# A change to a kernel

A Trainium2 kernel in raw Bass. Each change is traced through the code before it is run; then its result is given, and at the end why.

## The inputs

From the reference program:

~~~python
D_MODEL = 1024
BATCH = 1
SEQ = 512
DEPTH = 2
DEC_BATCH = 8
DEC_SEQ = 4
PAST_LEN = 4096
PAGE_SIZE = 128
N_A_LAYERS = DEPTH // 2
N_B_LAYERS = DEPTH - N_A_LAYERS
CONV_WIDTH = 31
D_FF = 4 * D_MODEL
N_HEADS = 8
QK_NOPE_DIM = 128
QK_ROPE_DIM = 64
V_HEAD_DIM = 128
Q_LORA = 768
KV_LORA = 256
ROPE_BASE = 10000.0
Q_BLOCK = 128
RMS_EPS = 1e-6
LN_EPS = 1e-5
ATTN_SCALE = (QK_NOPE_DIM + QK_ROPE_DIM) ** -0.5
kernel_name = 'yoco_conformer_conv_mla_decoder_step'
_drawn_inputs = setup_inputs
def setup_inputs(seed: int = 0) -> dict:
    key = jax.random.key(seed)
    ks = iter(jax.random.split(key, 40))
    f32 = jnp.float32
    n_pages = PAST_LEN // PAGE_SIZE
    n_used = DEC_BATCH * n_pages
    n_phys = (n_used * 5) // 4
    def nrm(shape, scale):
        return jax.random.normal(next(ks), shape, f32) * scale
    def gain(shape):
        return 1.0 + nrm(shape, 0.05)
    na, nbl = N_A_LAYERS, N_B_LAYERS
    d = D_MODEL
    page_table = jax.random.permutation(next(ks), n_phys)[:n_used].reshape(DEC_BATCH, n_pages).astype(jnp.int32)
    return {
        'x_prompt': nrm((BATCH, SEQ, d), 1.0),
        'x_sample': nrm((DEC_BATCH, DEC_SEQ, d), 1.0),
        'state_conv': nrm((na, DEC_BATCH, CONV_WIDTH - 1, d), 0.5),
        'cache_ckv': nrm((n_phys, PAGE_SIZE, KV_LORA), 1.0),
        'cache_kpe': nrm((n_phys, PAGE_SIZE, QK_ROPE_DIM), 1.0),
        'page_table': page_table,
        'g_mix': gain((DEPTH, d)),
        'g_ffn': gain((DEPTH, d)),
        'w_up': nrm((DEPTH, d, D_FF), d ** -0.5),
        'w_down': nrm((DEPTH, D_FF, d), 0.5 * D_FF ** -0.5),
        'w_pw1': nrm((na, d, 2 * d), d ** -0.5),
        'b_pw1': nrm((na, 2 * d), 0.02),
        'w_dw': nrm((na, CONV_WIDTH, d), CONV_WIDTH ** -0.5),
        'b_dw': nrm((na, d), 0.02),
        'g_cln': gain((na, d)),
        'b_cln': nrm((na, d), 0.02),
        'w_pw2': nrm((na, d, d), d ** -0.5),
        'b_pw2': nrm((na, d), 0.02),
        'g_kv_in': gain((d,)),
        'w_dkv': nrm((d, KV_LORA), d ** -0.5),
        'g_ckv': gain((KV_LORA,)),
        'w_kr': nrm((d, QK_ROPE_DIM), d ** -0.5),
        'w_uk': nrm((KV_LORA, N_HEADS, QK_NOPE_DIM), KV_LORA ** -0.5),
        'w_uv': nrm((KV_LORA, N_HEADS, V_HEAD_DIM), KV_LORA ** -0.5),
        'w_dq': nrm((nbl, d, Q_LORA), d ** -0.5),
        'g_q': gain((nbl, Q_LORA)),
        'w_uq': nrm((nbl, Q_LORA, N_HEADS * QK_NOPE_DIM), Q_LORA ** -0.5),
        'w_qr': nrm((nbl, Q_LORA, N_HEADS * QK_ROPE_DIM), Q_LORA ** -0.5),
        'w_o': nrm((nbl, N_HEADS * V_HEAD_DIM, d), (N_HEADS * V_HEAD_DIM) ** -0.5),
        'g_final': gain((d,)),
    }
def setup_inputs(seed=0):
    import zlib
    import numpy as np
    out = dict(_drawn_inputs(seed))
    spreads = {}
    factors = {'cache_ckv': 2.77,
     'cache_kpe': 5.254,
     'b_pw1': 2.716,
     'b_cln': 4.382,
     'b_pw2': 2.711,
     'g_q': 8.0}
    for name, (base, spread) in spreads.items():
        noise = np.random.default_rng([zlib.crc32(name.encode()), seed]).standard_normal(out[name].shape)
        drawn = base * np.exp(spread * noise) if base else spread * noise
        out[name] = __import__('jax').numpy.asarray(drawn.astype(out[name].dtype))
    for name, factor in factors.items():
        out[name] = (out[name] * factor).astype(out[name].dtype)
    return out
~~~

## The kernel

This version passes the check below. Parts that the changes do not touch are left out, as marked.

~~~python
from contextlib import ExitStack
import concourse.bass as bass
import numpy as np
from concourse import mybir
F32 = mybir.dt.float32
F32R = mybir.dt.float32r
I32 = mybir.dt.int32
ALU = mybir.AluOpType
ACT = mybir.ActivationFunctionType
AX = mybir.AxisListType
P = 128
D = 1024
DC = D // P
NP = 512
NB, NT = 8, 4
NS = NB * NT
T = NP + NS
HALF = T // 2
KH = DC // 2
# ... lines 20 to 22 left out
FB = FF // D
PAIRS = (FB - 1) * DC // 2
TAPS = 31
HIST = TAPS - 1
SB = 32
GROUPS = P // SB
PE_TAPS = 28
# ... lines 30 to 36 stand in the diff
QC, KC = QL // P, KL // P
PAST, PAGE = 4096, 128
PAGES = PAST // PAGE
RPC = 8
CK = P * RPC
CPS = PAST // CK
# ... lines 43 to 45 left out
SETS = 4
SK = CK // 2
NSC = NCH // 2
SPB = CPS // 2
# ... lines 50 to 55 left out
VEC, at = {}, 0
# ... lines 57 to 62 left out
CON, at = {}, 0
# ... lines 64 to 68 left out
    def __init__(self, eng, sem, lag=0, n=0):
        self.eng, self.sem, self.n = eng, sem, n - lag
# ... lines 71 to 78 left out
    units, blocks = [], []
    def block(name, n, k, cols, dmas=1):
# ... lines 81 to 127 left out
        x.after = None if held[x.place] is None else max(held[x.place:x.place + wide])
# ... lines 129 to 140 left out
def decoder_program(nc, xT, hist, vecs, cons, rope_tab, rows0, page_table, cache_ckv, cache_kpe, w_pw1, w_pw2, w_up, w_down,
                    w_dkv, w_kr, w_dq, w_uq, w_qr, w_uk, w_ukT, w_uv, w_o,
                    o_y, o_convp, o_convs, o_ckv, o_kpe):
    units, blocks = plan()
# ... lines 145 to 157 left out
    with ExitStack() as ctx:
        def sb(name, shape, dt=F32, to=ctx):
            return to.enter_context(nc.sbuf_tensor(name, shape, dt))
        def sem(name):
            return ctx.enter_context(nc.semaphore(name))
# ... lines 163 to 165 left out
        wh, wl = sb("wh", [P, 2, D], F32R), sb("wl", [P, 2, D], F32R)
        t0, t1 = sb("t0", [P, T]), sb("t1", [P, T])
        sq = sb("sq", [P, 2, T])
        acc = sb("acc", [P, T])
        rstd = sb("rstd", [P, T])
        vec, con = sb("vec", [P, NVEC]), sb("con", [P, NCON])
        qs = sb("qs", [P, KC + 2, NB, NS])
        eps = sb("eps", [P, 3])
# ... lines 174 to 178 left out
        ps = ctx.enter_context(nc.psum_tensor("ps", [P, 8, 512], F32))
        first_half = ExitStack()
        xh = sb("xh", [P, DC, T], F32R, first_half)
# ... lines 182 to 184 left out
        xl = sb("xl", [P, DC, T], F32R, first_half)
# ... lines 186 to 199 left out
        mean, acc2 = sb("mean", [P, T], F32, conv_mem), sb("acc2", [P, T], F32, conv_mem)
        invd = sb("invd", [P, P], F32, conv_mem)
        sm, var, rs = sb("sm", [P, 5, 2], F32, conv_mem), sb("var", [P, 5], F32, conv_mem), sb("rs", [P, 5], F32, conv_mem)
# ... lines 203 to 245 left out
        yo = sb("yo", [P, DC, T], F32, last_mem)
        last_mem.close()
        s_vec, s_con, s_hist, s_idx, s_att = (sem(n) for n in ("s_vec", "s_con", "s_hist", "s_idx", "s_att"))
        s_x = [sem(f"s_x{i}") for i in range(4)]
        w_in = [sem("w_in0"), sem("w_in1")]
        w_hi, w_lo = sem("w_hi"), sem("w_lo")
        mm, freed = sem("mm"), sem("freed")
        src, hi, lo = sem("src"), sem("hi"), sem("lo")
        t_in, t_sum, t_hi, t_lo = sem("t_in"), sem("t_sum"), sem("t_hi"), sem("t_lo")
        w_sum_dve, w_sum_pool = sem("w_sum_dve"), sem("w_sum_pool")
        u_copy, u_first, u_read = sem("u_copy"), sem("u_first"), sem("u_read")
        sq_src, sq_out, sq_used = sem("sq_src"), sem("sq_out"), sem("sq_used")
        sum_mm, root, recip = sem("sum_mm"), sem("root"), sem("recip")
        setup = sem("setup")
        dve_at, act_at, pool_at = sem("dve_at"), sem("act_at"), sem("pool_at")
        gate_in, gate = sem("gate_in"), sem("gate")
        u_out = sem("u_out")
        diag_out, conv_mm, conv_used = sem("diag_out"), sem("conv_mm"), sem("conv_used")
        part_act, part_dve, fold_mm = sem("part_act"), sem("part_dve"), sem("fold_mm")
        half_sum, half_mm, mean_out = sem("half_sum"), sem("half_mm"), sem("mean_out")
        stat_in, mean_mm, small_mm, var_out, rs_out, rs_mm = (
            sem(n) for n in ("stat_in", "mean_mm", "small_mm", "var_out", "rs_out", "rs_mm"))
        y_in = sem("y_in")
# ... lines 269 to 280 left out
        ko_mm, ko_out = sem("ko_mm"), sem("ko_out")
        n_mm, n_max, n_exp, n_pt, n_out = (sem(n) for n in ("n_mm", "n_max", "n_exp", "n_pt", "n_out"))
        zeros = sem("zeros")
        e_in, e_diff, e_exp, e_wn, e_fold, e_mm, e_out = (
# ... lines 285 to 290 stand in the diff
        ident4 = con[:, CON["ident4"]:CON["ident4"] + SB]
        ident32 = ident4[0:NS, :]
        def V(name, c=0):
            return vec[:, VEC[name] + c:VEC[name] + c + 1]
# ... lines 295 to 298 left out
            return nat[:, m - 2, :] if 2 <= m < CB - 1 else (nat0, nat1, nat6)[min(m, 2)][:, :]
        def rotaries(j):
            m = j % CB
            return kp[:, m - 2, :] if 2 <= m < CB - 1 else (kp0, kp1, kp6)[min(m, 2)][:, :]
# ... lines 303 to 311 stand in the diff
            return ps[:, (near, near + 1, 6, 2 - near, 4, 5, 7)[i], 0:HALF]
        act_of = ((mh, ml), (mh2, ml2))
        wsum = wuv[:, :, :, :].rearrange("p c h m -> p (c h m)").rearrange("p (s k m) -> p s k m", s=4, k=KH)
        S1, S2, S3, S4 = range(4)
        T1, T2, T3, T4N = range(4)
        def f32(ap):
            return ap.bitcast(F32)
        RING = (0, 1, 2, 7)
        SUMS = ps[:, 6:8, 0:HALF]
        def conv_bank(c):
            return 4 if c < DC - 1 else 0
        blocks5 = [slice(j * P, (j + 1) * P) for j in range(4)] + [slice(T - P, T)]
        RSTD = ps[:, 4:6, :].rearrange("p a b -> p (a b)")[:, 0:T]
# ... lines 325 to 328 left out
        TOFF = [0, 4 * P, 7 * P, 9 * P]
        TW = [4 * P, 3 * P, 2 * P, P]
# ... lines 331 to 334 left out
        def weight(w, u):
            un = units[u]
            at = un.place * KH * P
            return w[:, :, :].rearrange("p a b -> p (a b)")[:, at:at + un.nk * un.m].rearrange("p (c m) -> p c m", c=un.nk)
        def weight_raw(u):
            un = units[u]
            if un.kind == "uk":
                return wuk[:, :, un.n, :]
            if un.kind == "uv":
                return wuv[:, :, 2 * un.n:2 * un.n + 2, :].rearrange("p c h m -> p c (h m)")
            if un.kind == "sum":
                return wsum[:, un.c, :, :]
            b = blocks[un.block]
            place = raw[:, un.block % 2, 0:b["k"] * b["cols"]].rearrange("p (c m) -> p c m", c=b["k"])
            return place[:, un.k0:un.k0 + un.nk, un.col:un.col + P]
# ... lines 350 to 353 left out
        NORMS = [DC, DC, DC, DC, KC, QC, DC, DC]
# ... lines 355 to 360 left out
        def _(sp):
# ... lines 362 to 388 left out
            sp.dma_start(vec[:, :], vecs).then_inc(s_vec, 16)
            load(0)
            for i in range(4):
                sp.dma_start(x[:, 2 * i:2 * i + 2, :], xT[:, 2 * i:2 * i + 2, :]).then_inc(s_x[i], 16)
            sp.dma_start(con[:, :], cons).then_inc(s_con, 16)
# ... lines 394 to 396 left out
            sp.dma_start(pt[:, :], page_table).then_inc(s_idx, 16)
            sp.dma_start(r0[:, :], rows0).then_inc(s_idx, 16)
            for n in range(2, MB[0] + FB * DC - 2):
                if n == units[U_PW2].block + 2:
                    sp.wait_ge(state_out, 2)
                    sp.dma_start(o_convp, sc[:, :, :]).then_inc(s_out, 16)
                    sp.dma_start(o_convs, ss_[:, :, :, :]).then_inc(s_out, 16)
                load(n)
            sp.wait_ge(s_out, 32)
            sp.wait_ge(mm, LD[0] - 4)
            sp.dma_start(rope[:, :, :], rope_tab).then_inc(s_att, 16)
            sp.dma_start(wuk[:, :, :, :], w_uk.rearrange("(c p) h d -> p c h d", p=P)).then_inc(s_att, 16)
            load(MB[0] + FB * DC - 2)
            sp.dma_start(wuv[:, :, :, :], w_uv.rearrange("(c p) h v -> p c h v", p=P)).then_inc(s_att, 16)
            sp.dma_start(wukT[:, :, :], w_ukT).then_inc(s_att, 16)
            load(MB[0] + FB * DC - 1)
            for n in range(MB[0] + FB * DC, units[U_WO].block):
                if blocks[n]["name"] == "qr" and blocks[n]["n"] == 0:
                    sp.wait_ge(src, FB * DC + 3)
                    sp.dma_start(o_ckv, kv[:, 0:KC, :]).then_inc(s_out, 16)
                    sp.dma_start(o_kpe, kv[0:ROPE, KC, :]).then_inc(s_out, 16)
                load(n)
            for n in range(units[U_WO].block, len(blocks)):
                load(n)
            for c in range(DC - YP):
                if c < YP:
                    sp.wait_ge(y_out2, c + 1)
                    sp.dma_start(o_y[:, DC - YP + c, :], yo[:, DC - YP + c, :]).then_inc(s_out, 16)
                sp.wait_ge(y_out, c + 1)
                sp.dma_start(o_y[:, c, :], yo[:, c, :]).then_inc(s_out, 16)
            sp.wait_ge(s_out, 64 + 16 * DC)
        @block.gpsimd
        def _(pool):
            pf = nc.gpsimd
            def low(u):
                pool.wait_ge(w_hi, u + 1)
                pf.tensor_tensor(weight(wl, u), weight_raw(u), f32(weight(wh, u)), ALU.subtract).then_inc(w_lo, 1)
            def third_sum(layer, q):
                n = MB[layer] + DC // 2 + 2 * q
                pool.wait_ge(w_in[n % 2], blocks[n]["landed"])
                if q > 0:
                    pool.wait_ge(w_lo, LU[layer] + (q - 1) * PAIR + FACTORS)
                a11, a12, a21, a22 = pair_raw(layer, q)
                pf.tensor_tensor(wsum[:, S3, :, :], a11, a21, ALU.subtract).then_inc(w_sum_pool, 1)
            def fourth_sum(layer, q):
                pool.wait_ge(w_sum_dve, 2 * (layer * PAIRS + q) + 2)
                a11, a12, a21, a22 = pair_raw(layer, q)
                pf.tensor_tensor(wsum[:, S4, :, :], a12, wsum[:, S2, :, :], ALU.subtract).then_inc(w_sum_pool, 1)
            def mlp(layer):
# ... lines 446 to 448 left out
                for q in range(PAIRS):
                    u = LU[layer] + q * PAIR
                    low(u)
                    low(u + 1)
                    fourth_sum(layer, q)
                    for j in range(2, PAIR):
                        low(u + j)
                    if q + 1 < PAIRS:
                        third_sum(layer, q + 1)
                for j in range(DC):
                    low(LD[layer] + j)
            def diagonals(c):
                pool.wait_ge(s_con, 16)
                if c >= 2:
                    pool.wait_ge(conv_mm, c - 1)
                w = vec[:, VEC["w_dw"] + c * TAPS:VEC["w_dw"] + c * TAPS + PE_TAPS]
# ... lines 465 to 471 stand in the diff
            pool.wait_ge(diag_out, 1)
            pool.wait_ge(w_lo, 4)
            pf.memset(qs[64:128, KC, :, :], 0.0).then_inc(zeros, 1)
            pool.wait_ge(zeros, 1)
            pf.memset(qs[0:64, KC + 1, :, :], 0.0).then_inc(zeros, 1)
            pool.wait_ge(zeros, 2)
            pool.wait_ge(s_idx, 32)
            for k in range(CPS):
                pf.tensor_scalar(rows[:, :, k], pt[:, :], float(PAGE // RPC), None, ALU.mult).then_inc(pool_at, 1)
            pool.wait_ge(pool_at, CPS)
            for b in range(NB):
                pf.tensor_tensor(rows[:, b, :], rows[:, b, :], r0[:, :], ALU.add).then_inc(pool_at, 1)
# ... lines 484 to 494 left out
            def gather(j):
                if j >= CB:
                    pool.wait_ge(ko_mm, 1 + (j - CB) // 2 + 1)
                at = rows[:, j // CPS, j % CPS:j % CPS + 1]
# ... lines 499 to 512 left out
            pf.memset(fold_new[:, :, :], 0.0).then_inc(zeros, 1)
            pool.wait_ge(zeros, 3)
            pf.memset(e_g[:, SETS, :, 0], -BIG).then_inc(zeros, 1)
            pool.wait_ge(zeros, 4)
            pf.memset(e_g[:, SETS, :, 1], 0.0).then_inc(zeros, 1)
            pool.wait_ge(zeros, 5)
            low(U_WO)
            low(U_WO + 1)
            pool.wait_ge(pv_mm, NH)
            for j in range(4, NCH):
                gather(j)
            for u in range(U_WO + 2, ML[1]):
# ... lines 525 to 530 stand in the diff
        def _(act):
            af = nc.scalar
            src_, lo_sq, root_in = Seq(act, src), Seq(act, sq_used, 2), Seq(act, sum_mm)
            sq_in, gate_ = Seq(act, sq_src), Seq(act, gate_in)
            own = Seq(act, act_at)
            def load_roots():
                af.activation(eps[:, 2:3], eps[:, 0:1], ACT.Sqrt).then_inc(act_at, 1)
                own()
            def high(u):
                un = units[u]
                if un.kind == "sum":
# ... lines 542 to 551 left out
                af.activation(weight(wh, u), weight_raw(u), ACT.Copy).then_inc(w_hi, 1)
# ... lines 553 to 555 left out
            def split_hi(dst, a, scale=1.0):
                af.activation(dst, a, ACT.Copy, scale=scale).then_inc(hi, 1)
            nsq = [0]
            def square(a):
                lo_sq()
                af.activation(sq[:, nsq[0] % 2, :], a, ACT.Square).then_inc(sq_out, 1)
                nsq[0] += 1
            def root_of(dim, e=0, to=None):
                root_in()
                af.activation(halves(to or rstd[:, :]), SUMS, ACT.Sqrt, bias=eps[:, e:e + 1],
                              scale=1.0 / dim).then_inc(root, 1)
            def rotate(u):
                for k in range(4):
                    to, of = slice(32 * k, 32 * k + 32), slice(32 * (k ^ 1), 32 * (k ^ 1) + 32)
                    a = t0[of, :] if u == U_KR else ps[of, 2 * (u % 2):2 * (u % 2) + 2, 0:HALF]
                    af.activation(t1[to, :] if u == U_KR else halves(t1[to, :]), a, ACT.Copy).then_inc(rot, 1)
            def squares_after(c):
                for k in STAT_AFTER.get(c, ()):
                    sq_in()
                    square(v[:, k, :])
            def partial(c):
                act.wait_ge(conv_mm, c + 1)
                if c > 0:
                    act.wait_ge(fold_mm, c)
                for i in range(2):
                    af.activation(vst[:, i, :], ps[:, conv_bank(c) + i, :], ACT.Copy).then_inc(part_act, 1)
# ... lines 582 to 594 left out
            act.wait_ge(s_con, 16)
            for c in range(DC):
# ... lines 597 to 600 left out
                af.activation(t1[:, :], t1[:, :], ACT.Sigmoid, bias=V("b_pw1", DC + c)).then_inc(gate, 1)
                if c == DC - 1:
                    act.wait_ge(u_out, 2 * DC)
                    af.activation(ss_[:, :, :, :].rearrange("p c b t -> p (c b) t"),
                                  exs[:, :, :, NT:NT + HIST].rearrange("p c b t -> p (c b) t"), ACT.Copy).then_inc(state_out, 1)
                    af.activation(sc[:, :, :], ext[:, :, NP:NP + HIST], ACT.Copy).then_inc(state_out, 1)
                if c > 0:
# ... lines 608 to 615 stand in the diff
            af.activation(rs[:, :], var[:, :], ACT.Sqrt, bias=eps[:, 1:2], scale=1.0).then_inc(root, 1)
            y_ = Seq(act, y_in)
            for c in range(DC):
                y_()
                t = (t0, t1)[c % 2][:, :]
                af.activation(t, t, ACT.Silu, bias=V("b_cln", c), scale=V("g_cln", c)).then_inc(act_at, 1)
                own()
                split_hi(mh[:, c, :], t)
            def new_x(u, dst, g):
                ahead(u)
                c = units[u].n
                act.wait_ge(freed, units[u].done)
# ... lines 628 to 631 left out
            def scaled_x(layer, g, k):
# ... lines 633 to 635 left out
                for e in range(2):
                    c = k + e * KH
                    af.activation(bb[:, k % 2, e, :], x[:, c, :], ACT.Copy, scale=V(g, c)).then_inc(t_in, 1)
            def token_high(layer, k):
                act.wait_ge(t_sum, 4 * (layer * KH + k) + 4)
                af.activation(th[:, k, :, :], tt[:, k % 2, :, :], ACT.Copy).then_inc(t_hi, 1)
            def squared(f, j):
# ... lines 643 to 645 left out
                af.activation(act_of[f % 2][0][:, j, :], t, ACT.Square).then_inc(hi, 1)
# ... lines 647 to 703 left out
            for part in (slice(0, 64), slice(64, P)):
                at = slice(0, 2) if part.start == 0 else slice(2, 4)
# ... lines 706 to 772 left out
            for h in range(NH):
# ... lines 774 to 794 left out
                af.activation(mh[:, h, 0:NP], ps[:, 7, :], ACT.Copy).then_inc(pv_hi, 1)
                if h + 1 < NH and (h + 1) % 2 == 0:
                    rotary_samples((h + 1) // 2)
            def weights_out(b):
                act.wait_ge(e_diff, b + 1)
                af.activation(e_w[:, :, :], e_d[:, :, :], ACT.Exp, scale=SCALE).then_inc(e_exp, 1)
            def folded_out(b):
                act.wait_ge(e_mm, b + 1)
                af.activation(os_[:, :, :, NT * b:NT * b + NT].rearrange("p c h t -> p (c h) t"),
                              FOLDED.rearrange("p (a t) -> p a t", t=NT), ACT.Copy).then_inc(e_out, 1)
            def probs_out(i):
                act.wait_ge(kp_mm, i + 1)
                af.activation(pts[:, :, :].rearrange("p a b -> p (a b)"), ps[:, 5, :], ACT.Copy).then_inc(kp_out, 1)
# ... lines 808 to 813 left out
            af.activation(pn[:, :, :].rearrange("p a b -> p (a b)"), ps[0:NS, 5, 0:2 * P], ACT.Copy).then_inc(n_out, 1)
# ... lines 815 to 827 left out
            af.activation(mh[:, :, NP:T], ps[:, 5, 0:NH * NS].rearrange("p (h s) -> p h s", s=NS), ACT.Copy).then_inc(s_hi, 1)
            for c in range(DC):
                new_x(U_WO + c, xh2, "g_ffn1")
            mlp(1, "g_ffn1")
            for c in range(DC):
                u = LD[1] + c
                ahead(u)
# ... lines 835 to 841 stand in the diff
            hi_, sq_, root_, own = Seq(dve, hi), Seq(dve, sq_out), Seq(dve, root), Seq(dve, dve_at)
            nsq = [0]
            def link(ins):
                ins.then_inc(dve_at, 1)
                own()
            nlo = [0]
            def low(dst, a, high, scale=None):
                nlo[0] += 1
                hi_()
                if scale is None:
                    df.tensor_tensor(dst, a, f32(high), ALU.subtract).then_inc(lo, 1)
                else:
                    df.scalar_tensor_tensor(dst, a, scale, f32(high), ALU.mult, ALU.subtract).then_inc(lo, 1)
            def low_done():
                dve.wait_ge(lo, nlo[0])
            def add_square(begin):
                sq_()
                a = sq[:, nsq[0] % 2, :]
                if begin:
                    df.tensor_copy(acc[:, :], a).then_inc(sq_used, 1)
                else:
                    df.tensor_tensor(acc[:, :], acc[:, :], a, ALU.add).then_inc(sq_used, 1)
                nsq[0] += 1
                dve.wait_ge(sq_used, nsq[0])
            def reciprocal(to=None):
                root_()
                r = to or rstd[:, :]
                link(df.reciprocal(r, r))
            def scaled(u, dst):
                dve.wait_ge(mm, u + 1)
                df.tensor_tensor(halves(dst), acc_of(u), halves(rstd[:, :]), ALU.mult).then_inc(freed, 1)
                dve.wait_ge(freed, units[u].done)
            df.memset(eps[:, 0:1], RMS_EPS).then_inc(setup, 1)
            df.memset(eps[:, 1:2], LN_EPS).then_inc(setup, 1)
            link(df.memset(ext[:, :, 0:HIST], 0.0))
            link(df.memset(invd[:, :], 1.0 / D))
# ... lines 878 to 883 stand in the diff
            dve.wait_ge(s_hist, 16)
            dve.wait_ge(s_con, 16)
            def gates(c):
                dve.wait_ge(mm, 2 * c + 2)
                df.tensor_tensor(halves(t1[:, :]), acc_of(2 * c + 1), halves(rstd[:, :]), ALU.mult).then_inc(gate_in, 1)
                dve.wait_ge(gate_in, c + 1)
                dve.sem_inc(freed, 1)
            def gated(c):
                dve.wait_ge(gate, c + 1)
                df.scalar_tensor_tensor(ext[:, c, HIST:], t0[:, 0:NP], V("b_pw1", c), t1[:, 0:NP], ALU.add, ALU.mult).then_inc(u_out, 1)
                df.scalar_tensor_tensor(exs[:, c, :, HIST:], t0[:, NP:T].rearrange("p (b t) -> p b t", t=NT), V("b_pw1", c),
                                        t1[:, NP:T].rearrange("p (b t) -> p b t", t=NT), ALU.add, ALU.mult).then_inc(u_out, 1)
                dve.wait_ge(u_out, 2 * c + 2)
            def sample_taps(c):
                w = vec[:, VEC["w_dw"] + c * TAPS:VEC["w_dw"] + (c + 1) * TAPS].unsqueeze(1).to_broadcast([P, NB, TAPS])
                for t in range(NT):
                    df.tensor_tensor(tap[:, :, t, :], exs[:, c, :, t:t + TAPS], w, ALU.mult).then_inc(dve_at, 1)
# ... lines 901 to 904 left out
            def dve_taps(c):
                dst = v[:, c, 0:NP]
                for k in range(PE_TAPS, TAPS):
                    w, a = V("w_dw", c * TAPS + k), ext[:, c, k:k + NP]
                    if k == PE_TAPS:
                        link(df.tensor_scalar(dst, a, w, V("b_dw", c), ALU.mult, ALU.add))
                    else:
                        link(df.scalar_tensor_tensor(dst, a, w, dst, ALU.mult, ALU.add))
            def partial(c):
                dve.wait_ge(conv_mm, c + 1)
                if c > 0:
                    dve.wait_ge(fold_mm, c)
                for i in range(2, GROUPS):
                    df.tensor_copy(vst[:, i, :], ps[:, conv_bank(c) + i, :]).then_inc(part_dve, 1)
            def finish(c):
# ... lines 920 to 925 stand in the diff
                else:
                    link(df.tensor_tensor(total, total, a, ALU.add))
            def square_to(total, begin):
                sq_()
                a = sq[:, nsq[0] % 2, :]
                if begin:
                    df.tensor_copy(total, a).then_inc(sq_used, 1)
                else:
                    df.tensor_tensor(total, total, a, ALU.add).then_inc(sq_used, 1)
                nsq[0] += 1
                dve.wait_ge(sq_used, nsq[0])
            def statistics(c):
                if c < EARLY:
                    add_to(acc[:, :], v[:, c, :], c == 0)
                    if c == EARLY - 1:
                        dve.sem_inc(half_sum, 1)
                    return
                for k in STAT_AFTER[c]:
                    df.tensor_tensor(v[:, k, :], v[:, k, :], mean[:, :], ALU.subtract).then_inc(sq_src, 1)
                    nsub[0] += 1
                    dve.wait_ge(sq_src, nsub[0])
                    add_to(acc[:, :], v[:, k, :], k == 0)
                    square_to(acc2[:, :], k == 0)
            nsub = [0]
# ... lines 950 to 953 left out
            for c in range(DC):
                if c + 1 < DC:
                    scaled(2 * c + 2, t0[:, :])
                if c == EARLY + 1:
                    dve.wait_ge(half_mm, 1)
                    df.tensor_scalar(halves(mean[:, :]), SUMS, 1.0 / (EARLY * P), None, ALU.mult).then_inc(mean_out, 1)
                    dve.wait_ge(mean_out, 1)
                if 0 < c < DC - 1:
                    finish(c - 1)
                if c + 1 < DC:
                    gates(c + 1)
# ... lines 965 to 998 stand in the diff
                    normed_v(c + 1)
                low(ml[:, c, :], (t0, t1)[c % 2][:, :], mh[:, c, :])
            def new_x(u, dst, high, g, bias=None):
                c = units[u].n
                dve.wait_ge(mm, u + 1)
                if bias is None:
                    df.tensor_tensor(halves(x[:, c, :]), acc_of(u), halves(x[:, c, :]), ALU.add).then_inc(freed, 1)
                else:
                    df.scalar_tensor_tensor(halves(x[:, c, :]), acc_of(u), V(bias, c), halves(x[:, c, :]), ALU.add, ALU.add).then_inc(freed, 1)
                dve.wait_ge(freed, units[u].done)
                low(dst[:, c, :], x[:, c, :], high[:, c, :], V(g, c))
                add_square(c == 0)
            dve.wait_ge(s_out, 32)
            for c in range(DC):
                new_x(U_PW2 + c, xl, xh, "g_ffn0", "b_pw2")
            def relu(dst, a, scale, sem_=None):
                ins = df.scalar_tensor_tensor(dst, a, 0.0, scale, ALU.max, ALU.mult)
# ... lines 1016 to 1019 left out
            def down(u, c):
                dve.wait_ge(mm, u + 1)
                df.tensor_tensor(halves(x[:, c, :]), acc_of(u), halves(x[:, c, :]), ALU.add).then_inc(freed, 1)
            def token_sums(layer, k):
# ... lines 1024 to 1028 left out
                df.tensor_tensor(tt[:, i, T1, :], near[:, TB], near[:, TA], ALU.subtract).then_inc(t_sum, 1)
                df.tensor_tensor(tt[:, i, T3, :], far[:, TB], near[:, TB], ALU.subtract).then_inc(t_sum, 1)
                dve.wait_ge(t_sum, 4 * n + 1)
                df.tensor_tensor(tt[:, i, T2, :], far[:, TB], tt[:, i, T1, :], ALU.subtract).then_inc(t_sum, 1)
                dve.wait_ge(t_sum, 4 * n + 3)
                df.tensor_tensor(tt[:, i, T4N, :], far[:, TA], tt[:, i, T2, :], ALU.subtract).then_inc(t_sum, 1)
            def token_low(layer, k):
                dve.wait_ge(t_hi, layer * KH + k + 1)
                df.tensor_tensor(tl[:, k, :, :], tt[:, k % 2, :, :], f32(th[:, k, :, :]), ALU.subtract).then_inc(t_lo, 1)
# ... lines 1038 to 1226 left out
            def collect(b):
# ... lines 1228 to 1230 left out
                at, g = SPB * (b % 2), NS * (b % SETS)
# ... lines 1232 to 1243 left out
            def weights(b):
# ... lines 1245 to 1253 left out
                df.tensor_scalar(wn[:, :, :], e_w[:, :, :], e_m[:, 2:3], None, ALU.mult).then_inc(e_wn, 1)
# ... lines 1255 to 1262 left out
            df.tensor_scalar(nmxn[:, :], stn[:, :, 0], -SCALE, None, ALU.mult).then_inc(n_max, 2)
            keys(0, (3, 5, 7, 9))
            for i in range(NSC):
# ... lines 1266 to 1268 left out
                df.tensor_scalar(nmx[:, i % SETS:i % SETS + 1], m, -SCALE, None, ALU.mult).then_inc(ks_max, 1)
# ... lines 1270 to 1283 left out
            df.tensor_tensor(ml[:, :, NP:T], ps[:, 5, 0:NH * NS].rearrange("p (h s) -> p h s", s=NS), f32(mh[:, :, NP:T]), ALU.subtract).then_inc(s_lo, 1)
            for c in range(DC):
                new_x(U_WO + c, xl2, xh2, "g_ffn1")
            mlp(1, FB * DC + 3 + NH // 2)
            for c in range(DC):
# ... lines 1289 to 1300 stand in the diff
            lo_, root_ = Seq(pe, lo), Seq(pe, root, 1)
# ... lines 1302 to 1310 stand in the diff
                cols = cols or [(h, slice(h * HALF, (h + 1) * HALF), HALF) for h in range(2)]
# ... lines 1312 to 1320 stand in the diff
                nsum[0] += 1
                pe.wait_ge(sq_used, sum(NORMS[:nsum[0]]))
                root_()
                for h in range(2):
                    m = tf.matmul(ps[:, 6 + h, 0:HALF], ones, acc[:, h * HALF:(h + 1) * HALF], start=True, stop=True)
                m.then_inc(sum_mm, 1)
            def query_sums():
                nsum[0] += 1
                pe.wait_ge(sq_used, sum(NORMS[:nsum[0]]))
                root_()
                for i in range(4):
                    tf.matmul(ps[:, 6, i:i + 1], acc[:, i * P:(i + 1) * P], ones[:, 0:1], start=True, stop=True)
                tf.matmul(ps[:, 6, 4:4 + NS], ones, acc[:, NP:T], start=True, stop=True).then_inc(sum_mm, 1)
            def run(u0, n, ah, al, fresh=True):
                for j in range(n):
                    product(u0 + j, ah, al, fresh and j == 0)
                    if j == 0:
                        sums()
            def tap_products(c):
                pe.wait_ge(diag_out, c + 1)
                pe.wait_ge(u_out, 2 * (c + 1))
                if 0 < c < DC - 1:
                    pe.wait_ge(conv_used, c)
# ... lines 1344 to 1350 stand in the diff
                            part = slice(SB * i, SB * (i + 1))
                            m = tf.matmul(ps[SB * j:SB * (j + 1), conv_bank(c) + i, :], diag[part, c % 2, s + j, :], ext[part, c, s + j:s + j + NP],
                                          start=(s == 0), stop=(s == PE_TAPS - GROUPS))
                m.then_inc(conv_mm, 1)
            def fold_products(c):
                pe.wait_ge(part_act, 2 * (c + 1))
                pe.wait_ge(part_dve, 2 * (c + 1))
                for i in range(GROUPS):
                    m = tf.matmul(ps[SB * i:SB * (i + 1), conv_bank(c), :], ident4, vst[:, i, :], start=True, stop=True)
                m.then_inc(fold_mm, 1)
            def total(matrix, a):
                for h in range(2):
                    m = tf.matmul(ps[:, 6 + h, 0:HALF], matrix, a[:, h * HALF:(h + 1) * HALF], start=True, stop=True)
                return m
            def product_pair(u, ah, al):
                def chunk(w_, k):
                    for n, (w, a) in enumerate(((wh, ah), (wh, al), (wl, ah))):
                        for h in range(2):
                            m = tf.matmul(ps[:, 2 * (w_ % 2) + h, 0:HALF], weight(w, w_)[:, k, :], a[:, k, h * HALF:(h + 1) * HALF],
                                          start=(k == 0 and n == 0), stop=(k == DC - 1 and n == 2))
                    return m
                begin(u)
                begin(u + 1)
# ... lines 1374 to 1378 left out
                    if k >= LAG:
                        chunk(u + 1, k - LAG)
                for k in range(DC - LAG, DC):
# ... lines 1382 to 1393 stand in the diff
                    total(ones, acc).then_inc(half_mm, 1)
                if 0 < c < DC - 1:
                    fold_products(c - 1)
                if c + 1 < DC:
# ... lines 1398 to 1413 stand in the diff
            for j in range(5):
                at = slice(0, P) if j < 4 else slice(P - NS, P)
                m = tf.matmul(RSTD[:, j * P:j * P + (P if j < 4 else NS)], rs[:, j:j + 1].to_broadcast([P, P]), ident[:, at],
                              start=True, stop=True)
            m.then_inc(rs_mm, 1)
            product_pair(U_PW2, mh, ml)
            for c in range(2, DC):
                product(U_PW2 + c, mh, ml)
            def factor(u, i, ah, al, part):
                pe.wait_ge(w_lo, u + i + 1)
                hw, lw = weight(wh, u + i), weight(wl, u + i)
                for k in range(KH):
                    for n, (w, a) in enumerate(((hw, ah), (hw, al), (lw, ah))):
                        m = tf.matmul(factor_out(u, i), w[:, k, :], part(a, k), start=(k == 0 and n == 0), stop=(k == KH - 1 and n == 2))
                m.then_inc(mm, 1)
            def down_half(u, ah, al):
                k0 = units[u].k0
                pe.wait_ge(w_lo, u + 1)
                if k0 == 0:
                    pe.wait_ge(freed, units[u].out - 1)
# ... lines 1434 to 1513 left out
            def turned(h):
                pe.wait_ge(pr_out, 4 * h + 4)
                for j in range(4):
                    for i in range(j, 4):
                        at = (3 * P if j == 3 else 0) + (i - j) * P
                        at = at - P if j == 3 else at
# ... lines 1520 to 1523 left out
            def outputs(h):
                pe.wait_ge(freed, units[UV[h // 2][1]].done)
                for j in range(4):
                    if j < 3:
                        pe.wait_ge(pt_lo, 3 * h + j + 1)
                    at = slice(TOFF[j], TOFF[j] + TW[j])
# ... lines 1530 to 1612 left out
            def folded(b):
# ... lines 1614 to 1616 left out
                for c in range(KC):
                    cols = slice(c * P, (c + 1) * P)
# ... lines 1619 to 1680 left out
            for h in range(NH):
                for k in range(KC):
                    m = tf.matmul(ps[:, 5, h * NS:(h + 1) * NS], wuv[:, k, h, :], os_[:, k, h, :], start=(k == 0), stop=(k == KC - 1))
            m.then_inc(s_mm, 1)
            out_first(U_WO + 1, range(DC))
            pe.wait_ge(s_lo, 1)
            for c in range(2):
                out_second(U_WO + c)
# ... lines 1689 to 1695 stand in the diff
    import concourse.bacc as bacc
    from concourse.bass_utils import run_bass_kernel_spmd as run_kernel
    n = np.asarray
    features = lambda a: n(a).reshape(-1, P).T
    tokens = np.concatenate([n(x_prompt)[0], n(x_sample).reshape(NS, D)], 0)
# ... lines 1701 to 1738 left out
~~~

## The check

Each version is built for the chip and then run in the instruction-level simulator with its race detector on. The run must end, and the outputs must be finite and agree with the reference within bounds. A version can fail by a data race, a semaphore race, a deadlock, NaN or inf, wrong values, a read of memory that it has not written, or a refusal by the build. The simulator fills memory that was never written with NaN and refuses most reads of bytes that still belong to an earlier tile. The race detector takes semaphore waits and drains, with what follows from them, as order. Queue order serves between TensorE's matmuls and transposes, except in the row-tile case below; on another engine it does not order a compute instruction's write after an earlier compute instruction's read, whatever the distance. It also counts as data races, when nothing orders them, two engines on one PSUM bank and 32-partition quadrant, reads included; two matmuls from different row tiles of one tiling mode into one bank and quadrant; and two Pool instructions in which different Q7 cores both read or both write the same 16 partitions, the cores being counted from each operand's start partition. A wait on an engine's compute instruction covers its earlier compute instructions. Most reads of SBUF or PSUM bytes last written under another tensor's name are refused, padding included.

## Change 1, to the kernel above

~~~diff
--- before.py
+++ after.py
@@ -30,7 +30,7 @@
 EARLY = 2
 STAT_AFTER = {2: (0, 2), 3: (1, 3), 4: (4,), 5: (5,), 6: (6,), 7: (7,)}
 LAG = 3
-YP = 3
+YP = 2
 NH = 8
 ROPE = 64
 QL, KL = 768, 256
@@ -285,6 +285,7 @@
             sem(n) for n in ("e_in", "e_diff", "e_exp", "e_wn", "e_fold", "e_mm", "e_out"))
         s_mm, s_hi, s_lo = sem("s_mm"), sem("s_hi"), sem("s_lo")
         y_out, y_out2, s_out = sem("y_out"), sem("y_out2"), sem("s_out")
+        f_mm, f_sum, f_root, f_recip = (sem(n) for n in ("f_mm", "f_sum", "f_root", "f_recip"))
         ident = con[:, CON["ident"]:CON["ident"] + P]
         ones = con[:, CON["ones"]:CON["ones"] + P]
         cos, sin = rope[:, 0, :], rope[:, 1, :]
@@ -303,9 +304,10 @@
         mask_new = con[:, CON["maskn"]:CON["maskn"] + 2 * NS].rearrange("p (a b) -> p a b", a=2)
         def halves(ap):
             return ap.rearrange("p (a b) -> p a b", a=2)
+        def bank_of(u):
+            return 4 if u == 2 else 2 * (units[u].out % 2)
         def acc_of(u):
-            b = 2 * (units[u].out % 2)
-            return ps[:, b:b + 2, 0:HALF]
+            return ps[:, bank_of(u):bank_of(u) + 2, 0:HALF]
         TA, TB = slice(0, HALF), slice(HALF, T)
         def factor_out(u, i):
             near = 2 * (units[u].out % 2)
@@ -465,7 +467,7 @@
                 pf.tensor_tensor(diag[:, c % 2, :, :], ident4.unsqueeze(1).to_broadcast([P, PE_TAPS, SB]),
                                  w.unsqueeze(2).to_broadcast([P, PE_TAPS, SB]), ALU.mult).then_inc(diag_out, 1)
             low(0)
-            low(1)
+            pool.wait_ge(w_lo, 2)
             low(2)
             low(3)
             diagonals(0)
@@ -525,6 +527,7 @@
                 low(u)
             mlp(1)
             pool.wait_ge(recip, 1)
+            pool.wait_ge(y_in, 2 * DC)
             for c in range(DC - YP, DC):
                 pf.tensor_tensor(yo[:, c, :], yo[:, c, :], rstd[:, :], ALU.mult).then_inc(y_out2, 1)
         @block.scalar
@@ -608,8 +611,8 @@
                     partial(c - 1)
                 squares_after(c - 2)
             load_roots()
+            squares_after(DC - 2)
             partial(DC - 1)
-            squares_after(DC - 2)
             squares_after(DC - 1)
             root_in()
             act.wait_ge(var_out, 1)
@@ -835,7 +838,10 @@
                 act.wait_ge(freed, units[u].done)
                 square(x[:, c, :])
                 af.activation(yo[:, c, :], x[:, c, :], ACT.Copy, scale=V("g_final", c)).then_inc(y_in, 1)
-            root_of(D)
+            act.wait_ge(f_sum, 1)
+            af.activation(t0[:, 16:21], t0[:, 0:5], ACT.Sqrt, bias=eps[:, 0:1], scale=1.0 / D).then_inc(f_root, 1)
+            act.wait_ge(f_mm, 3)
+            af.activation(rstd[:, :], RSTD, ACT.Copy).then_inc(recip, 1)
         @block.vector
         def _(dve):
             df = nc.vector
@@ -878,6 +884,9 @@
             dve.wait_ge(s_vec, 16)
             for c in range(DC):
                 low(xl[:, c, :], x[:, c, :], xh[:, c, :], V("g_mix0", c))
+            dve.wait_ge(w_lo, 1)
+            dve.wait_ge(w_hi, 2)
+            df.tensor_tensor(weight(wl, 1), weight_raw(1), f32(weight(wh, 1)), ALU.subtract).then_inc(w_lo, 1)
             for c in range(DC):
                 add_square(c == 0)
             reciprocal()
@@ -920,6 +929,8 @@
                 dve.wait_ge(fold_mm, c + 1)
                 df.tensor_tensor(v[:, c, 0:NP], v[:, c, 0:NP], ps[:, conv_bank(c), :], ALU.add).then_inc(conv_used, 1)
                 dve.wait_ge(conv_used, c + 1)
+            def shifted(c):
+                link(df.tensor_tensor(v[:, c, :], v[:, c, :], mean[:, :], ALU.subtract))
             def add_to(total, a, begin):
                 if begin:
                     link(df.tensor_copy(total, a))
@@ -965,34 +976,47 @@
                     gated(c + 1)
                     sample_taps(c + 1)
                 dve_taps(c)
-                partial(c)
-                if c == DC - 1:
-                    finish(c - 1)
-                if c > 0:
-                    statistics(c - 1)
-            finish(DC - 1)
-            statistics(DC - 1)
+                if c < DC - 1:
+                    partial(c)
+                    if c > 0:
+                        statistics(c - 1)
+            k = DC - 2
+            finish(k)
+            df.tensor_tensor(v[:, k, :], v[:, k, :], mean[:, :], ALU.subtract).then_inc(sq_src, 1)
+            nsub[0] += 1
+            dve.wait_ge(sq_src, nsub[0])
+            shifted(DC - 1)
+            add_to(acc[:, :], v[:, k, :], False)
+            partial(DC - 1)
+            square_to(acc2[:, :], False)
             dve.sem_inc(stat_in, 1)
+            dve.wait_ge(fold_mm, DC)
+            df.tensor_tensor(v[:, DC - 1, 0:NP], v[:, DC - 1, 0:NP], ps[:, conv_bank(DC - 1), :], ALU.add).then_inc(sq_src, 1)
+            dve.wait_ge(small_mm, 1)
+            link(df.tensor_copy(sm[:, :, :], ps[:, 4, 0:10].rearrange("p (a b) -> p a b", b=2)))
             def centred(c):
                 df.tensor_tensor(halves(v[:, c, :]), halves(v[:, c, :]), SUMS, ALU.subtract).then_inc(sq_src, 1)
             dve.wait_ge(mean_mm, 1)
-            for c in range(3):
+            for c in range(2):
                 centred(c)
-            dve.wait_ge(small_mm, 1)
-            link(df.tensor_scalar(sm[:, :, :], ps[:, 4, 0:10].rearrange("p (a b) -> p a b", b=2), 1.0 / D, None, ALU.mult))
+            dve.wait_ge(small_mm, 2)
+            dve.sem_inc(sq_used, 1)
+            nsq[0] += 1
+            link(df.tensor_tensor(sm[:, :, :], ps[:, 4, 10:20].rearrange("p (a b) -> p a b", b=2), sm[:, :, :], ALU.add))
             link(df.tensor_tensor(var[:, :], sm[:, :, 0], sm[:, :, 0], ALU.mult))
             df.tensor_tensor(var[:, :], sm[:, :, 1], var[:, :], ALU.subtract).then_inc(var_out, 1)
-            for c in range(3, 5):
-                centred(c)
+            centred(2)
             root_()
             df.reciprocal(rs[:, :], rs[:, :]).then_inc(rs_out, 1)
-            for c in range(5, DC):
+            for c in range(3, DC - 1):
                 centred(c)
-            dve.wait_ge(rs_mm, 1)
-            dve.wait_ge(sq_src, 2 * DC)
             def normed_v(c):
                 df.tensor_tensor((t0, t1)[c % 2][:, :], v[:, c, :], RSTD, ALU.mult).then_inc(y_in, 1)
+            dve.wait_ge(rs_mm, 1)
+            dve.wait_ge(sq_src, 2 * DC - 1)
             normed_v(0)
+            centred(DC - 1)
+            dve.wait_ge(sq_src, 2 * DC)
             for c in range(DC):
                 if c + 1 < DC:
                     low_done()
@@ -1289,12 +1313,18 @@
                 u = LD[1] + c
                 dve.wait_ge(mm, u + 1)
                 df.tensor_tensor(halves(x[:, c, :]), acc_of(u), halves(x[:, c, :]), ALU.add).then_inc(freed, 1)
-                add_square(c == 0)
+                if c < DC - 1:
+                    add_square(c == 0)
+            dve.wait_ge(f_mm, 1)
+            link(df.tensor_copy(t0[:, 0:5], ps[:, 6, 0:5]))
+            dve.wait_ge(f_mm, 2)
+            df.tensor_tensor(t0[:, 0:5], ps[:, 6, 5:10], t0[:, 0:5], ALU.add).then_inc(f_sum, 1)
+            dve.wait_ge(f_root, 1)
+            df.reciprocal(t0[:, 16:21], t0[:, 16:21]).then_inc(f_recip, 1)
             dve.wait_ge(y_in, 2 * DC)
-            reciprocal()
-            dve.sem_inc(recip, 1)
+            dve.wait_ge(f_mm, 3)
             for c in range(DC - YP):
-                df.tensor_tensor(yo[:, c, :], yo[:, c, :], rstd[:, :], ALU.mult).then_inc(y_out, 1)
+                df.tensor_tensor(yo[:, c, :], yo[:, c, :], RSTD, ALU.mult).then_inc(y_out, 1)
         @block.tensor
         def _(pe):
             tf = nc.tensor
@@ -1302,9 +1332,9 @@
             nsum = [0]
             def begin(u):
                 pe.wait_ge(w_lo, u + 1)
-                if units[u].out >= 2:
+                if units[u].out > 2:
                     pe.wait_ge(freed, units[u].out - 1)
-            def product(u, ah, al, fresh=False, cols=None):
+            def product(u, ah, al, fresh=False, cols=None, norm_at=None):
                 begin(u)
                 hw, lw = weight(wh, u), weight(wl, u)
                 nk = units[u].nk
@@ -1312,9 +1342,12 @@
                 for k in range(nk):
                     if fresh:
                         lo_()
+                    if k == norm_at:
+                        pe.wait_ge(s_con, 16)
+                        sums()
                     for n, (w, a) in enumerate(((hw, ah), (hw, al), (lw, ah))):
                         for bank, part, width in cols:
-                            m = tf.matmul(ps[:, 2 * (u % 2) + bank, 0:width], w[:, k, :], a[:, k, part],
+                            m = tf.matmul(ps[:, bank_of(u) + bank, 0:width], w[:, k, :], a[:, k, part],
                                           start=(k == 0 and n == 0), stop=(k == nk - 1 and n == 2))
                 m.then_inc(mm, 1)
             def sums():
@@ -1344,7 +1377,7 @@
                 if c == DC - 1:
                     pe.wait_ge(freed, 2 * DC)
                 for s in range(0, PE_TAPS, GROUPS):
-                    if c == DC - 1 and s == 2 * GROUPS:
+                    if c == DC - 1 and s == 4 * GROUPS:
                         fold_products(c - 1)
                     for i in range(GROUPS):
                         for j in range(GROUPS):
@@ -1382,12 +1415,10 @@
                     m = chunk(u + 1, k)
                 m.then_inc(mm, 1)
             product(0, xh, xl, True)
-            pe.wait_ge(s_con, 16)
-            sums()
             product(1, xh, xl)
             for c in range(DC):
                 if c + 1 < DC:
-                    product(2 * c + 2, xh, xl)
+                    product(2 * c + 2, xh, xl, norm_at=2 if c == 0 else None)
                 if c == EARLY + 1:
                     pe.wait_ge(half_sum, 1)
                     pe.wait_ge(part_dve, 2 * c)
@@ -1398,16 +1429,28 @@
                     product(2 * c + 3, xh, xl)
                 if c == 0:
                     root_()
+                    pe.wait_ge(freed, 3)
                 if c == EARLY + 1:
                     pe.wait_ge(mean_out, 1)
                 tap_products(c)
             fold_products(DC - 1)
+            def mean_part(a, begin, end):
+                for h in range(2):
+                    m = tf.matmul(ps[:, 6 + h, 0:HALF], invd[:, :], a[:, h * HALF:(h + 1) * HALF], start=begin, stop=end)
+                return m
+            def small_part(at, a):
+                for j, b in enumerate(blocks5):
+                    m = tf.matmul(ps[:, 4, at + 2 * j:at + 2 * j + 1], a[:, b], invd[:, 0:1], start=True, stop=True)
+                return m
             pe.wait_ge(stat_in, 1)
-            total(invd[:, :], acc).then_inc(mean_mm, 1)
-            for j, b in enumerate(blocks5):
-                for e, a in enumerate((acc, acc2)):
-                    m = tf.matmul(ps[:, 4, 2 * j + e:2 * j + e + 1], a[:, b], ones[:, 0:1], start=True, stop=True)
-            m.then_inc(small_mm, 1)
+            mean_part(acc, True, False)
+            small_part(0, acc)
+            small_part(1, acc2).then_inc(small_mm, 1)
+            pe.wait_ge(sq_src, DC)
+            mean_part(v[:, DC - 1, :], False, True).then_inc(mean_mm, 1)
+            small_part(10, v[:, DC - 1, :])
+            pe.wait_ge(sq_out, 2 * DC)
+            small_part(11, sq[:, (2 * DC - 1) % 2, :]).then_inc(small_mm, 1)
             nsum[0] += 1
             pe.sem_inc(sum_mm, 1)
             pe.wait_ge(rs_out, 1)
@@ -1689,7 +1732,20 @@
             for c in range(2, DC):
                 product(U_WO + c, mh, ml)
             mlp(1, xh2, xl2)
-            sums()
+            def last_sums(at, a):
+                for j, b in enumerate(blocks5):
+                    m = tf.matmul(ps[:, 6, at + j:at + j + 1], a[:, b], ones[:, 0:1], start=True, stop=True)
+                m.then_inc(f_mm, 1)
+            pe.wait_ge(sq_used, sum(NORMS) - 1)
+            last_sums(0, acc)
+            pe.wait_ge(sq_out, sum(NORMS))
+            last_sums(5, sq[:, (sum(NORMS) - 1) % 2, :])
+            pe.wait_ge(f_recip, 1)
+            for j in range(5):
+                at = slice(0, P) if j < 4 else slice(P - NS, P)
+                m = tf.matmul(RSTD[:, j * P:j * P + (P if j < 4 else NS)], t0[:, 16 + j:17 + j].to_broadcast([P, P]), ident[:, at],
+                              start=True, stop=True)
+            m.then_inc(f_mm, 1)
 def kernel(x_prompt, x_sample, state_conv, cache_ckv, cache_kpe, page_table, g_mix, g_ffn, w_up, w_down,
            w_pw1, b_pw1, w_dw, b_dw, g_cln, b_cln, w_pw2, b_pw2, g_kv_in, w_dkv, g_ckv, w_kr, w_uk, w_uv,
            w_dq, g_q, w_uq, w_qr, w_o, g_final):
~~~

### Trace

1. The diff, hunk by hunk.
- `YP` goes from 3 to 2: output chunks split between DVE (0..5) and Pool (6, 7).
- New semaphores `f_mm`, `f_sum`, `f_root`, `f_recip`.
- `bank_of(u)`: unit 2 goes to PSUM banks 4 and 5, the rest keep the parity of `out`.
- Pool drops `low(1)` for a wait on `w_lo` 2. DVE computes that low part and increments `w_lo`.
- Pool waits `y_in` 16 before the final multiply.
- ACT runs `squares_after(6)` before `partial(7)`.
- ACT tail: `root_of(D)` becomes a root on `t0[:, 16:21]` and a copy of `RSTD` (banks 4, 5) to `rstd`.
- DVE LayerNorm tail: `shifted`, the last fold added under `sq_src`, bank 4 columns 0..9 copied to `sm`, columns 10..19 added, `centred` redistributed.
- DVE final norm: reads bank 6 columns 0..4 and 5..9, takes a reciprocal, multiplies by `RSTD`.
- PE: `begin`, `norm_at`, fold of chunk 6 at `s == 16`, a wait on `freed` 3, split mean and small sums, split last sums and the broadcast of the root.

2. Does the shared `w_lo` give a semaphore race? Pool's `low(0)` makes 1. DVE waits for `w_lo` 1 and `w_hi` 2, then makes 2. Pool waits 2 before `low(2)` makes 3. The increments form a chain, so each value has one meaning. `w_hi` 2 also carries ACT's read of raw unit 1, hence its landing. No fault shows.

3. Unit 2 in banks 4 and 5. Unit 3 waits `freed` 2 before it takes banks 2 and 3 again; unit 4 waits `freed` 3. `tap_products(0)` writes banks 4..7. `freed` counts scaled(0) = 1, gates(0) = 2, scaled(2) = 3, and PE waits 3 first. The sums at k = 2 write banks 6 and 7, outside unit 2's open group. The wait closes the reuse of bank 4. Whether ACT issues `high(2)` before its first root, which waits for the sums inside product(2), lies in the left-out lines 582 to 594, and `high(1)` before its third square likewise; neither can be decided here.

4. Chunks 6 and 7 of the convolution. In the DVE loop `statistics` now runs for 0..5, giving 2+2+1+1 = 6 subtractions. Chunk 6 makes `sq_src` 7. Its `finish` waits `fold_mm` 7, which PE produces inside `tap_products(7)` after `part_act` 14 and `part_dve` 14; partial(6) on each engine has been issued by then. PE folds into bank 4 while the taps of chunk 7 use banks 0..3. ACT's square of chunk 6 needs `sq_src` 7 and `sq_used` 13, so moving it before `partial(7)` makes no cycle. `conv_used` now stops at 7; the printed waits ask at most 6.

5. Square accounting. DVE's `square_to` for chunk 6 makes `sq_used` 15. ACT's sixteenth square writes slot 1 under lag 2, asking 14. PE waits `sq_out` 16 and reads slot (16-1)%2 = 1. DVE adds the sixteenth `sq_used` after `small_mm` 2, which covers that read. Consistent.

6. The mean group in banks 6 and 7: `mean_part(acc, True, False)` opens it, then `mean_part(v[:, 7, :], False, True)` adds. Between them only bank 4 is written, so its bits survive. DVE reads after `mean_mm` 1. The `sq_src` counts are 8, centred(0, 1) = 10, centred(2) = 11, centred(3..6) = 15, which matches the wait on 2*DC-1, and 16 after centred(7). Closed by those waits.

7. Bank 4 in the small sums. PE in order: `small_part(1, acc2).then_inc(small_mm, 1)`, `pe.wait_ge(sq_src, DC)`, the mean part, then `small_part(10, v[:, DC - 1, :])`, writing bank 4 columns 10, 12, .. 18. DVE in order: the add that makes `sq_src` 8, `dve.wait_ge(small_mm, 1)`, then `tensor_copy(sm, ps[:, 4, 0:10])`. Is PE's second write held until that copy is done? `sq_src` 8 comes from an instruction before the copy. The only further PE wait is `sq_out` 16, set by ACT, which needs `sq_src` 8 and `sq_used` 14, again both earlier than the copy. No increment issued after the copy is waited on before `small_part(10)`. So DVE reads bank 4 in all four quadrants while PE may write bank 4 in all four. The columns differ, but the PSUM page of the Trainium skill puts a collision at bank and quadrant whatever the columns. The order is missing.

8. The same form in the last norm. PE: `last_sums(0, acc)` gives `f_mm` 1, then a wait on `sq_out` sum(NORMS), then `last_sums(5, ...)` writes bank 6 columns 5..9. DVE: after `f_mm` 1 it copies `ps[:, 6, 0:5]`. ACT's last square depends on DVE's `freed`, an instruction ahead of that copy. Nothing makes PE wait for the copy, so bank 6 is open in the same way.

9. `RSTD` at the end. ACT waits `f_mm` 3 and copies banks 4 and 5 to `rstd`. DVE waits `f_mm` 3 too and multiplies with `RSTD` as an input. Does a semaphore order the two? `f_sum` and `f_recip` are earlier than `f_mm` 3, and `recip` goes only to Pool. DVE's `y_in` 16 comes from ACT's products before its copy. Two engines therefore read banks 4 and 5 unordered, and the check counts reads against reads. This holds on every schedule: both are released by one increment.

10. Remaining places. `t0[:, 16:21]` is written by ACT and inverted by DVE after `f_root`, and PE waits `f_recip`: ordered. Pool's chunks 6, 7 and DVE's 0..5 do not overlap. The SP loop over `DC - YP` = 6 chunks sends 6 + 2 outputs, in line with its final count 64 + 16*8. The added `y_in` wait gives Pool the ACT writes of `yo`. Operands are legal: each DVE instruction has one PSUM tensor input.

11. Weighing. Provided the unseen ACT order lets product(2) reach the first sums, the arithmetic and counts hold. The first fault met is bank 4 in the LayerNorm sums (step 7), followed by bank 6 and the paired read of banks 4 and 5. All are unordered accesses by two engines to one bank and quadrant, which the race detector is expected to report.

Verdict before the run: it fails with a data race (chance of passing: 4 in 100).

### Result

The version failed with a data race.

~~~text
PsumBankConflict: PSUM bank conflict (core 0): DVE READ(ps) and the earlier PE WRITE(ps) both use PSUM bank 4, partitions 0-31, and nothing orders them: the earlier instruction is PE instruction #1721 and engine DVE is only synchronized with PE instructions through #1712.
Prior Instruction I-8071 :  PE Matmult out=[dt.float32@ps_set+2061:[[4096, 128], [1, 1]]] in=[dt.float32@invd_set:[[128, 128], [1, 1]], dt.float32@sq_set+672:[[1088, 128], [1, 128]]] start_tensor_calc=True stop_tensor_calc=True tile_size=(128, 128) tile_position=(0, 0) 
Current Instruction I-4062 : DVE TensorCopy wait:S[small_mm]>=1 out=[dt.float32@sm_set:[[10, 128], [1, 10]]] in=[dt.float32@ps_set+2048:[[4096, 128], [1, 10]]]  update:S[dve_at]++1
~~~

## Trying a fix

Step 7 found it: the prior write is `small_part(11, ...)` at column 13 (2061 - 2048) of bank 4, the current read the `sm` copy after `small_mm` 1, which covers PE only through #1712. Steps 8 and 9 name the same slip in bank 6 and in `RSTD`; all three are mended.

~~~diff
--- before.py
+++ after.py
@@ -1003,5 +1003,5 @@
             dve.sem_inc(sq_used, 1)
             nsq[0] += 1
-            link(df.tensor_tensor(sm[:, :, :], ps[:, 4, 10:20].rearrange("p (a b) -> p a b", b=2), sm[:, :, :], ALU.add))
+            link(df.tensor_tensor(sm[:, :, :], ps[:, 5, 10:20].rearrange("p (a b) -> p a b", b=2), sm[:, :, :], ALU.add))
             link(df.tensor_tensor(var[:, :], sm[:, :, 0], sm[:, :, 0], ALU.mult))
             df.tensor_tensor(var[:, :], sm[:, :, 1], var[:, :], ALU.subtract).then_inc(var_out, 1)
@@ -1319,9 +1319,9 @@
             link(df.tensor_copy(t0[:, 0:5], ps[:, 6, 0:5]))
             dve.wait_ge(f_mm, 2)
-            df.tensor_tensor(t0[:, 0:5], ps[:, 6, 5:10], t0[:, 0:5], ALU.add).then_inc(f_sum, 1)
+            df.tensor_tensor(t0[:, 0:5], ps[:, 7, 5:10], t0[:, 0:5], ALU.add).then_inc(f_sum, 1)
             dve.wait_ge(f_root, 1)
             df.reciprocal(t0[:, 16:21], t0[:, 16:21]).then_inc(f_recip, 1)
             dve.wait_ge(y_in, 2 * DC)
-            dve.wait_ge(f_mm, 3)
+            dve.wait_ge(recip, 1)
             for c in range(DC - YP):
                 df.tensor_tensor(yo[:, c, :], yo[:, c, :], RSTD, ALU.mult).then_inc(y_out, 1)
@@ -1441,5 +1441,5 @@
             def small_part(at, a):
                 for j, b in enumerate(blocks5):
-                    m = tf.matmul(ps[:, 4, at + 2 * j:at + 2 * j + 1], a[:, b], invd[:, 0:1], start=True, stop=True)
+                    m = tf.matmul(ps[:, 4 + at // 10, at + 2 * j:at + 2 * j + 1], a[:, b], invd[:, 0:1], start=True, stop=True)
                 return m
             pe.wait_ge(stat_in, 1)
@@ -1735,5 +1735,5 @@
             def last_sums(at, a):
                 for j, b in enumerate(blocks5):
-                    m = tf.matmul(ps[:, 6, at + j:at + j + 1], a[:, b], ones[:, 0:1], start=True, stop=True)
+                    m = tf.matmul(ps[:, 6 + at // 5, at + j:at + j + 1], a[:, b], ones[:, 0:1], start=True, stop=True)
                 m.then_inc(f_mm, 1)
             pe.wait_ge(sq_used, sum(NORMS) - 1)
~~~

The late sums move to banks 5 and 7, so the early copies of banks 4 and 6 meet no PE write. Bank 5 was last read before `fold_mm` 7, and `rs_out` follows the new read of it. `recip` 1 puts DVE's `RSTD` reads after ACT's copy, with no cycle. The risk is a left-out reader of bank 7 in the last MLP, or a fault elsewhere in the large change that the first one hid; both look modest. Chance of passing: 82 in 100.

The patched version failed with a data race.

~~~text
RaceCondition: Single-core race (core 0)
READ(sq) without proper synchronization with prior op WRITE(sq) which is Activation instruction #91, but this READ is only synchronized with Activation instructions through #90.
Prior Instruction I-1657 : ACT Activation wait:S[sq_used]>=15 out=[dt.float32@sq_set:[[1088, 128], [1, 544]]] in=[dt.float32@x_set:[[4352, 128], [1, 544]], 0, 1, 0] func=ActivationFunctionType.Square  update:S[sq_out]++1
Current Instruction I-4123 : DVE TensorCopy wait:S[sq_out]>=16 out=[dt.float32@acc_set:[[544, 128], [1, 544]]] in=[dt.float32@sq_set:[[1088, 128], [1, 544]]]  update:S[sq_used]++1
  F
~~~

### A second try, on top of the first

The first try's bank 4 conflict is gone; a fault it hid now shows. DVE's `TensorCopy` from `sq` to `acc` waits `sq_out` 16 but reads slot 0, which Activation #91 refills after `sq_used` 15: the seventeenth square, the first after `U_PW2`. Recounted, DVE calls `sq_()` 8 times for the first norm and, in `square_to`, 7 times for chunks 0..6. The change gives the sixteenth square to PE through `small_part(11, ...)`; the DVE lines replacing its consumption advance `sq_used` and `nsq[0]` to 16, but leave `sq_` at 15. So `add_square(True)` asks for 16 where it needs 17, and every later call is one short. The repair has to advance `sq_` once, beside those two counts. Raising the one reported wait would leave the later ones short. The final norm hands its last square to PE likewise, but no DVE square follows it.

~~~diff
--- before.py
+++ after.py
@@ -1001,4 +1001,5 @@
                 centred(c)
             dve.wait_ge(small_mm, 2)
+            sq_()
             dve.sem_inc(sq_used, 1)
             nsq[0] += 1
~~~

The added call waits for `sq_out` 16, which PE already required before `small_mm` 2, so it cannot deadlock. The next call then asks for 17, and all later slots and counts agree again. The other printed counters still match. The remaining risk is the final norm, which the runs may not have reached: its bank 7, `t0` and `RSTD` accesses lean on left-out lines of the last MLP. Chance of passing: 85 in 100.

The patched version passed the check.

The passing run confirms that both reported faults are gone and that the patched counts and waits end with right values; the patched version was not run on a chip. The patch cures the faults. The added `sq_()` brings no new order at its own place, since `small_mm` 2 already follows `sq_out` 16; it raises every later `sq_()` wait by one, and that orders the reads of `sq`. The `recip` wait gives up the overlap of DVE's last products with ACT's `RSTD` copy, which was the unordered pair of step 9. The bank 7 split and the `recip` wait were not tested alone.

## Why change 1 failed

The rule that decides the first fault, in the check and in the PSUM page of the Trainium skill, is bank and quadrant; disjoint columns do not help. Before the change one `small_mm` increment followed all the small sums, so DVE read bank 4 when PE had finished them.

The second fault is a count. A wait derived from a software counter is right only if the counter moves once for each item produced, whoever consumes it. Before the change `statistics(DC - 1)` took the sixteenth square through `square_to`, which called `sq_()` and advanced the other counts together.

A chip can be harmed by the first fault: the same page gives `PSUM_COLLISION` and wrong read data for a TensorE write overlapping a VectorE read in one bank and quadrant. Not run there.

The trace in hindsight. Step 7 decided it and found the first cause. The detector named the later `small_part(11, ...)` rather than `small_part(10, ...)`; the same missing order admits both.

Step 5 is false in "Consistent." It followed `sq_used` and the slots but not DVE's own `sq_()` count, and the second run showed the resulting wait. Step 11's "the arithmetic and counts hold" fails with it. Step 4 is false in "the printed waits ask at most 6": `finish(6)` waits for `conv_used` 7, which its own add supplies, so no fault comes of it. The patched version adds `sq_()`.

Steps 8 and 9 name further conflicts, which no run reported; the patched version mends both before they could show. Step 3 left ACT's early order open, on left-out lines. The patch does not touch it, and the passing run met no deadlock there.

To carry over. When a PSUM reduction is split so that one engine reads early partial sums while TensorE writes later ones, check that a TensorE wait covers the read or that the parts use different banks or different quadrants. When an instruction is replaced by a hand-made increment, check that every software counter it advanced still advances.
